# A change to a kernel

A Trainium2 kernel in raw Bass. Each change is traced through the code before it is run; then its result is given, and at the end why.

## The inputs

From the reference program:

~~~python
D_MODEL = 1024
BATCH = 1
SEQ = 256
DEPTH = 2
N_EVEN = (DEPTH + 1) // 2
N_ODD = DEPTH // 2
N_SUB = 3
RMS_EPS = 1e-6
FFN_RES = 0.5
D_FF = ((8 * D_MODEL // 3 + 127) // 128) * 128
POOL_WINDOWS = (2, 4, 8, 16)
POOL_GROUPS = len(POOL_WINDOWS)
POOL_DIM = D_MODEL // 2
POOL_GROUP_DIM = POOL_DIM // POOL_GROUPS
D_SSM = D_MODEL
SSD_HEADDIM = 64
SSD_HEADS = D_SSM // SSD_HEADDIM
SSD_GROUPS = 2
D_STATE = 128
CONV_K = 4
CONV_DIM = D_SSM + 2 * SSD_GROUPS * D_STATE
SSD_CHUNK = 128
IN_AB = POOL_DIM + D_SSM + CONV_DIM + SSD_HEADS
OUT_AB = POOL_DIM + D_SSM
MLA_HEADS = 16
QK_NOPE = 64
QK_ROPE = 32
V_DIM = 64
Q_LORA = 768
KV_LORA = 256
IN_MLA = Q_LORA + KV_LORA + QK_ROPE
ROPE_THETA = 10000.0
Q_BLOCK = 128
DEPTH_2 = 1
MEM_LEN = 256
HEAD_DIM = 64
N_HEADS = D_MODEL // HEAD_DIM
N_KV_GROUPS = 4
HEADS_PER_GROUP = N_HEADS // N_KV_GROUPS
CMP_BLOCK = 32
CMP_STRIDE = 16
SEL_BLOCK = 64
SEL_TOP_N = 16
WINDOW = 512
SEL_Q_CHUNK = 16
CONV_CH = D_MODEL
CONV_WIDTH = 31
def setup_inputs(seed=0):
    out = dict(first_inputs(seed))
    for name, value in second_inputs(seed + 1).items():
        if name != "x":
            out[name + "_2"] = value
    return out
def setup_inputs(seed=0):
    import zlib
    import numpy as np
    out = dict(_drawn_inputs(seed))
    spreads = {}
    factors = {'pool_scale': 6.117,
     'ssd_conv_b': 7.591,
     'ssd_d': 8.0,
     'ssd_norm_g': 4.305,
     'mla_q_norm_g': 8.0,
     'mla_kv_norm_g': 8.0,
     'norm_mix_g_2': 6.385,
     'conv_dw_b_2': 11.392,
     'conv_ln_g_2': 23.351,
     'conv_ln_b_2': 21.917,
     'cmp_pos_2': 3.568,
     'norm_x_g_2': 168.146,
     'norm_ffn_g_2': 11.502,
     'final_norm_g_2': 22.836}
    for name, (base, spread) in spreads.items():
        noise = np.random.default_rng([zlib.crc32(name.encode()), seed]).standard_normal(out[name].shape)
        drawn = base * np.exp(spread * noise) if base else spread * noise
        out[name] = __import__('jax').numpy.asarray(drawn.astype(out[name].dtype))
    for name, factor in factors.items():
        out[name] = (out[name] * factor).astype(out[name].dtype)
    return out
~~~

## The kernel

This version passes the check below. Parts that the changes do not touch are left out, as marked.

~~~python
from contextlib import ExitStack
import math
import numpy as np
import concourse.bass as bass
from concourse import mybir
F32 = mybir.dt.float32
F32R = mybir.dt.float32r
I32 = mybir.dt.int32
ALU = mybir.AluOpType
ACT = mybir.ActivationFunctionType
AX = mybir.AxisListType.X
P = 128
D = 1024
L = 256
QT = L // P
KT = D // P
FF = 2816
FT = FF // P
FG = FT // 2
# ... lines 20 to 22 left out
RING = 6
MODC = 512
N_MOD = 2 * 9 * D // MODC
HEADS = 16
N_CMP = (L - 32) // 16 + 1
COLS = [("c", 8), ("mod_b", 144), ("norm_g", 48), ("pool_scale", 4), ("conv_w", 48), ("conv_b", 12),
# ... lines 29 to 40 left out
COL, NCOL = offsets(COLS)
# ... lines 42 to 49 left out
def build(nc, a):
    n_stream = N_BLOCKS
    ctx = ExitStack()
    with ctx:
# ... lines 54 to 73 left out
        cols = sb("cols", [P, NCOL])
        small = sb("small", [P, NSML])
        cst = sb("cst", [P, NCST])
        modc = sb("modc", [P, 144])
# ... lines 78 to 82 left out
        same_lane = sb("same_lane", [P, 4, 32])
        mod_lanes, mod_sum = sb("mod_lanes", [P, 16]), sb("mod_sum", [P, 4])
# ... lines 85 to 90 left out
        ps = [ctx.enter_context(nc.psum_tensor(f"ps{i}", [P, 512], F32)) for i in range(8)]
        gate_dram = nc.dram_tensor("gate_scratch", [6, D], F32, kind="Internal").ap()
        u_dram = nc.dram_tensor("u_scratch", [HEADS, P, 384], F32, kind="Internal").ap()
        def col(name, i=0, n=1):
            return cols[:, COL[name][0] + i:COL[name][0] + i + n]
        def cs(name, lo=0, hi=None, rows=P):
            s, e = CST[name]
            return cst[0:rows, s + lo:(e if hi is None else s + hi)]
        def sm(name, lo=0, hi=None, rows=slice(0, P)):
# ... lines 100 to 111 left out
        V, A, T, G = Count("vector_steps"), Count("scalar_steps"), Count("tensor_steps"), Count("pool_steps")
# ... lines 113 to 122 left out
        mod_cols, mod_added = sem("mod_columns"), sem("mod_added")
        mod_swapped, mod_summed, mod_gathered = sem("mod_blocks_swapped"), sem("mod_lanes_summed"), sem("mod_lanes_gathered")
        mod_taken = sem("mod_sum_taken")
# ... lines 126 to 128 left out
        block = ctx.enter_context(nc.Block())
        E, VE, TE, GE = nc.scalar, nc.vector, nc.tensor, nc.gpsimd
        blocks = {"pe": 0, "hi": 0, "lo": 0}
# ... lines 132 to 150 left out
            def _(act):
                split_hi(act, h)
# ... lines 153 to 156 left out
                def _(dve):
                    split_lo(dve, h)
# ... lines 159 to 165 left out
                def _(dve):
                    split_lo(dve, h)
# ... lines 168 to 221 left out
        def _(pool):
# ... lines 223 to 235 left out
            GE.tensor_tensor(same_lane[:, :, :], lanes[0], lanes[1], ALU.add).then_inc(G.sem, G.up())
            for g in (2, 3):
                pool.wait_ge(G.sem, G.n)
                GE.tensor_tensor(same_lane[:, :, :], same_lane[:, :, :], lanes[g], ALU.add).then_inc(G.sem, G.up())
            pool.wait_ge(mod_landed[1][1], 16)
            pool.dma_start(small[:, :], a["small"]).then_inc(small_in.sem, small_in.up(16))
        PRE = 4
# ... lines 243 to 262 left out
        def mod_products(dve, c, ks, turns=PRE, first=False):
            for k in ks:
# ... lines 265 to 269 left out
                if k == 0:
                    if not first:
                        dve.wait_ge(mod_cols, turns)
                        if not isinstance(c, int) or c > turns:
                            dve.wait_ge(mod_swapped, c - turns)
# ... lines 275 to 279 left out
        def mod_turn(pe, c, first=False, place=0):
            pe.wait_ge(mod_step, c * 8 + 8)
            if not first:
                pe.wait_ge(mod_added, c)
            total = modp_first[c] if first else modp
            for j in range(4):
                at, wide = (32 * (4 * c + j), 32) if first else (place + 64 * j, 64)
                last = TE.matmul(ps[7][:, at:at + wide], total[:, j * P:(j + 1) * P], cs("ones", 0, wide), start=True, stop=True)
            last.then_inc(mod_cols, 1)
        def mod_fold(dve, c, turns):
            n = c - turns
            dve.wait_ge(mod_step, c * 8 + 8)
            VE.transpose(mod_swap, modp).then_inc(mod_swapped, 1)
            dve.wait_ge(mod_swapped, n + 1)
# ... lines 294 to 313 stand in the diff
            pool.wait_ge(mod_taken, n + 1)
            sl = slice(c * 4, c * 4 + 4) if isinstance(c, int) else bass.ds(c * 4, 4)
# ... lines 316 to 328 stand in the diff
                for half in range(2):
                    mod_load(act, half, c)
            act.wait_ge(first_in.sem, first_in.n)
            E.activation(cact[:, :], col("c", 0, 8), ACT.Silu).then_inc(A.sem, A.up())
# ... lines 333 to 357 left out
        def normalize(src, dst, src_ready, landed_first=None, scale_after=0):
            pooled = {}
            halves = (slice(0, 512), slice(512, 1024))
            for q in range(QT):
                @block.scalar
                def _(act):
# ... lines 364 to 366 left out
                    for f, fs in enumerate(halves):
                        act.wait_ge(V.sem, src_ready[q, f])
# ... lines 369 to 379 left out
            def _(dve):
# ... lines 381 to 387 left out
                for q in range(QT):
                    dve.wait_ge(G.sem, pooled[q])
                    for f, fs in enumerate(halves):
                        VE.tensor_scalar(dst(q)[:, fs], src(q)[:, fs], st[:, 16 + q:17 + q], None, ALU.mult).then_inc(V.sem, V.up())
# ... lines 392 to 404 left out
        def _(act):
            split_hi(act, 2)
        @block.vector
        def _(dve):
            for c in range(2, PRE):
                mod_products(dve, c, range(KT), first=True)
            split_lo(dve, 2)
        bias_at = bias_products()
        @block.tensor
        def _(pe):
# ... lines 415 to 421 left out
            mod_turn(pe, 3, first=True)
        @block.vector
        def _(dve):
            dve.wait_ge(mod_cols, PRE)
            VE.tensor_tensor(modc[:, 0:4 * PRE], ps[7][:, :].rearrange("p (a b) -> p a b", b=32)[:, :, 0], col("mod_b", 0, 4 * PRE), ALU.add).then_inc(mod_added, PRE)
        @block.scalar
        def _(act):
            for half in range(2):
# ... lines 430 to 437 stand in the diff
                fs = slice(f * 512, (f + 1) * 512)
                @block.scalar
                def _(act):
                    act.wait_ge(V.sem, ready[q, f])
                    if (q, f) == (0, 0):
                        act.wait_ge(A.sem, start)
                    E.activation(junk[:, 2 * q + f, :], src(q)[:, fs], ACT.Square, scale=1.0 / 32,
# ... lines 445 to 460 left out
            def _(act):
                act.wait_ge(G.sem, rooted[0])
                E.activation(rstd_diag[:, 0, :], ident, ACT.Copy, scale=st[:, 16:17]).then_inc(A.sem, A.up())
# ... lines 464 to 473 stand in the diff
                VE.tensor_scalar(rstd_diag[:, 1, :], ident, st[:, 17:18], None, ALU.mult).then_inc(V.sem, V.up())
            diag_at[1] = (V.n, A.n)
            return diag_at
        x_ready = {}
# ... lines 478 to 491 stand in the diff
            elif segs and segs[0] == (0, D):
                src = dst
            elif segs:
# ... lines 495 to 517 left out
                def _(dve):
                    dve.wait_ge(G.sem, G.n)
                    for q in range(QT):
                        for s, (b, e) in enumerate(segs):
                            i = q * n + s
                            VE.tensor_scalar(dst(q)[:, b:e], src(q)[:, b:e], st[:, 16 + i:17 + i], None, ALU.mult).then_inc(V.sem, V.up())
                        for f in range(2):
                            src_ready[q, f] = V.n
                src = dst
# ... lines 527 to 532 left out
            def in_bank(kt):
                if by_tokens:
                    place = in_bank_of[kt]
                else:
                    place = 4 + kt if kt < 4 else 6 + kt % 2
                return ps[place][:, 0:L]
            in_bank_of = (4, 5, 0, 1, 6, 7, 2, 3) if early == 4 else (2, 4, 0, 1, 6, 7, 5, 3)
            def transpose_tile(kt, qs):
                @block.tensor
                def _(pe):
                    if kt == 0 and qs[0] == 0:
                        keep_busy(ps[4], busy)
# ... lines 545 to 552 stand in the diff
                        pe.wait_ge(V.sem, added[(0, 1) if in_bank_of[kt] not in (2, 3) else (1, in_bank_of[kt] - 2)])
                    prior = kt - 2
# ... lines 555 to 559 left out
                    for q in qs:
                        if by_tokens:
                            pe.wait_ge(V.sem, diag_at[q][0])
                            pe.wait_ge(A.sem, diag_at[q][1])
                        else:
                            pe.wait_ge(V.sem, src_ready[q, kt // 4])
# ... lines 566 to 619 left out
                def _(dve):
                    dve.wait_ge(A.sem, hi_step[kt])
                    VE.tensor_tensor(lo2, src2, hi2.bitcast(F32), ALU.subtract).then_inc(V.sem, V.up())
                kt_ready[kt0 + kt] = kt_ready[kt0 + kt + 1] = (V.n, hi_step[kt])
# ... lines 624 to 639 stand in the diff
                for k in (kt, kt + 1):
# ... lines 641 to 649 left out
        def split_T(src, kt, n):
            @block.scalar
            def _(act):
# ... lines 653 to 655 left out
                E.activation(t_hi[:, kt:kt + n, :].rearrange("p a b -> p (a b)"), src, ACT.Copy).then_inc(A.sem, A.up())
            @block.vector
            def _(dve):
                dve.wait_ge(A.sem, A.n)
                VE.tensor_tensor(t_lo[:, kt:kt + n, :].rearrange("p a b -> p (a b)"), src,
                                   t_hi[:, kt:kt + n, :].rearrange("p a b -> p (a b)").bitcast(F32), ALU.subtract).then_inc(V.sem, V.up())
# ... lines 662 to 664 left out
        def gate_row(kind):
# ... lines 666 to 669 left out
            def _(pool):
                pool.wait_ge(mod_added, min(N_MOD, kind[0] // 4 + 2))
                pool.wait_ge(V.sem, V.n)
                GE.tensor_scalar(gcol[:, :], modc[:, kind[0]:kind[0] + 8], float(kind[1]), None, ALU.mult).then_inc(G.sem, G.up())
# ... lines 674 to 682 left out
        def rows_product(n_kt, width, kt0=0, kind=None, put_off=False, chained=False, tile_of=None):
# ... lines 684 to 691 left out
            h0 = blocks["pe"]
            hv_of[0] = hv
            for group in groups:
                blocks["pe"] += len(group)
                @block.tensor
                def _(pe):
# ... lines 698 to 702 left out
                    for q in range(QT):
                        qs = slice(q * P, (q + 1) * P)
# ... lines 705 to 734 left out
        def narrow_product(n, bank, ahead=0):
# ... lines 736 to 789 left out
        def columns_product(n_tiles, evac, chained=False, shift=0, tile_of=None, early_tiles=0, after=None):
            fresh = turned["at"] == (V.n, A.n)
            tile = tile_of or (lambda k: k)
            for pair in range(n_tiles // 2):
# ... lines 794 to 837 left out
                if after is not None:
                    after(pair, 1)
        def mod_first(c, place_free=False, halves=(0, 1)):
            @block.scalar
            def _(act):
                if not place_free:
                    act.wait_ge(V.sem, V.n)
                    act.wait_ge(T.sem, T.n)
# ... lines 846 to 861 stand in the diff
                split = KT // 2 if first and fresh else 0
                for k in range(split):
                    pe.wait_ge(V.sem, kt_ready[k][0])
                    pe.wait_ge(A.sem, kt_ready[k][1])
                    for j in (0, 2):
                        if k == 0:
                            pe.wait_ge(lo_done, h0 + j + 1)
                            if call > 0:
# ... lines 870 to 874 left out
                for t in range(2):
                    for which in range(2):
                        j = 2 * t + which
                        if not split or which == 1:
                            pe.wait_ge(lo_done, h0 + j + 1 + RING * i)
# ... lines 880 to 899 left out
                if last_body:
                    for q in range(QT):
                        qs = slice(q * P, (q + 1) * P)
                        for f, t in ((0, 0), (1, 0), (0, 1), (1, 1)) if q == 0 else ((0, 0), (0, 1), (1, 0), (1, 1)):
                            j = 4 + t
                            if q == 0 and f == 0:
                                pe.wait_ge(lo_done, h0 + j + 1 + RING * i)
# ... lines 907 to 916 left out
                for t in range(2):
# ... lines 918 to 920 left out
                    for q in range(QT):
                        qs = slice(q * P, (q + 1) * P)
# ... lines 923 to 950 left out
            def act_body(act, i, static, mod, more, owes):
                for t in range(2):
                    if wide and not (static and i == 0):
                        act.wait_ge(used, h0 + 2 * t + 1 + RING * i)
# ... lines 955 to 958 left out
                        act.wait_ge(used, h0 + 2 * t + 2 + RING * i)
# ... lines 960 to 967 left out
                    act.wait_ge(used, h0 + 2 * t + 2 + RING * i)
# ... lines 969 to 977 left out
            def wide_dve_body(dve, i, static):
                for t in range(2):
                    ga, gb = ps[4 + t], ps[6 + t]
                    dve.wait_ge(used, h0 + 2 * t + 1 + RING * i)
# ... lines 982 to 984 left out
                    dve.wait_ge(used, h0 + 2 * t + 2 + RING * i)
# ... lines 986 to 993 left out
                    if t == 1 and static and i == FG - 1 and residual is not None:
                        lo_owed.append(h0 + 3 + RING * (i + 1))
                    else:
                        lo_next(dve, i, 2 * t + 1, static)
                if not (static and i == FG - 1):
                    lo_next(dve, i, 4, static)
                    lo_next(dve, i, 5, static)
            def dve_body(dve, i, static, mod):
                if wide and not (static and i == 0):
# ... lines 1003 to 1011 stand in the diff
                    if mod is not None and t == 0 and not opening:
                        mod_products(dve, mod, range(4 * t + 2, 4 * t + 4), turns)
# ... lines 1014 to 1019 left out
                    if opening and t == 1:
# ... lines 1021 to 1046 stand in the diff
                        pe.wait_ge(V.sem, V0)
# ... lines 1048 to 1064 stand in the diff
                        with dve.Fori(lo, hi) as i:
                            dve_body(dve, i, False, mod_of(i))
                    else:
                        dve_body(dve, lo, True, mod_of(lo))
                if owing:
                    @block.gpsimd
# ... lines 1071 to 1109 stand in the diff
            for q in range(QT):
                for f in range(2):
                    @block.vector
                    def _(dve):
# ... lines 1114 to 1121 left out
                        if kind is not None:
# ... lines 1123 to 1126 left out
                            dve.wait_ge(V.sem, V.n)
                            VE.tensor_tensor(x[:, q, fs], x[:, q, fs], product[:, f, :], ALU.add).then_inc(V.sem, V.up())
# ... lines 1129 to 1135 stand in the diff
                before = A.n
                def gain_and_scale():
                    @block.vector
                    def _(dve):
# ... lines 1140 to 1142 left out
                        dve.wait_ge(mod_added, (max(sh, sc) + 8) // 4)
                        VE.scalar_tensor_tensor(out=sg[:, :], in0=modc[:, sc:sc + 8], scalar=1.0, in1=gain(0, 8),
                                                  op0=ALU.add, op1=ALU.mult).then_inc(V.sem, V.up())
# ... lines 1146 to 1152 stand in the diff
        def mod_at(layer, which):
            return layer * 72 + which * 8
        owed[0] = RING - 3
# ... lines 1156 to 1163 stand in the diff
        zT = ar(7268, KT, L)
# ... lines 1165 to 1169 left out
        state = ar(14984, D)
# ... lines 1171 to 1176 stand in the diff
            pool.wait_ge(T.sem, T.n)
# ... lines 1178 to 1180 left out
        gate_row((mod_at(0, 5), 1.0))
# ... lines 1182 to 1198 left out
            def _(act):
                act.wait_ge(V.sem, V.n)
                E.activation(dte, dtu, ACT.Exp).then_inc(A.sem, A.up())
                E.activation(alog, rowv[:, 16:32], ACT.Exp).then_inc(A.sem, A.up())
            @block.vector
            def _(dve):
                dve.wait_ge(A.sem, A.n)
                VE.tensor_scalar(dtu, dte, 1.0, None, ALU.add).then_inc(V.sem, V.up())
            @block.scalar
            def _(act):
                act.wait_ge(V.sem, V.n)
                E.activation(dtv, dtu, ACT.Ln).then_inc(A.sem, A.up())
# ... lines 1211 to 1260 left out
            def _(act):
                act.wait_ge(V.sem, tapped[pair])
                E.activation(xc[:, 2 * pair:2 * pair + 2, :], xc[:, 2 * pair:2 * pair + 2, :], ACT.Silu).then_inc(A.sem, A.up())
# ... lines 1264 to 1301 left out
            def _(act):
                act.wait_ge(V.sem, small_at["sums"])
                E.activation(dend, dend, ACT.Exp).then_inc(A.sem, A.up())
# ... lines 1305 to 1315 left out
            def _(act):
                act.wait_ge(T.sem, at)
                E.activation(btok[:, :, :].rearrange("p a b -> p (a b)"), ps[6][:, 0:2 * P], ACT.Copy).then_inc(A.sem, A.up())
# ... lines 1319 to 1344 left out
            def _(dve):
                dve.wait_ge(T.sem, at - 1)
                dve.wait_ge(A.sem, narrow_at)
                VE.tensor_copy(cbt, ps[7][:, :]).then_inc(V.sem, V.up())
            small_at["cb"] = V.n
            @block.scalar
            def _(act):
                act.wait_ge(T.sem, at)
                for g in range(2):
                    E.activation(state[:, g * 512:(g + 1) * 512], ps[2 + g][:, :], ACT.Copy).then_inc(A.sem, A.up())
# ... lines 1355 to 1357 left out
        for pair in range(8):
            bank = ps[4 + pair % 2]
            for half in range(2):
                h = blocks["pe"]
                blocks["pe"] += 1
                sl = h % RING
                @block.tensor
                def _(pe):
# ... lines 1366 to 1368 left out
                    for k in range(begun[0] if (pair, half) == (0, 0) else 0, KT):
# ... lines 1370 to 1373 left out
                        last = triple(bank[:, half * L:(half + 1) * L], t_hi[:, k, :], t_lo[:, k, :],
                                      w_hi[:, sl, ws], w_lo[:, sl, ws], True, k == 0, k == KT - 1)
# ... lines 1376 to 1379 left out
            if pair == 0:
# ... lines 1381 to 1386 stand in the diff
                step_sizes()
# ... lines 1388 to 1400 left out
        def _(act):
            act.dma_start(u_dram, u_keep[:, :].unsqueeze(1)
                          .to_broadcast([HEADS, P, 384])).then_inc(scratch.sem, scratch.up(16))
# ... lines 1404 to 1427 left out
        def z_half():
# ... lines 1429 to 1435 left out
            sl = h % RING
# ... lines 1437 to 1462 left out
        def place(n):
# ... lines 1464 to 1562 left out
            def _(act):
                act.wait_ge(V.sem, gated_at[quad])
                E.activation(zT[:, two, :], xc[:, two, :], ACT.Square).then_inc(A.sem, A.up())
# ... lines 1566 to 1616 left out
        wide, root = st[:, 52:56], st[:, 56:60]
        y_hi = {}
        def group_sums():
# ... lines 1620 to 1632 left out
            def _(dve):
                dve.wait_ge(T.sem, at)
                VE.tensor_scalar(wide, ps[7][:, :].rearrange("p (a b) -> p a b", b=P)[:, :, 0], 1.0 / 512, EPS, ALU.mult,
                                 ALU.add).then_inc(V.sem, V.up())
            at = V.n
            @block.gpsimd
            def _(pool):
                pool.wait_ge(V.sem, at)
                GE.tensor_tensor(root, wide, st[:, 60:61].to_broadcast([P, 4]), ALU.pow).then_inc(G.sem, G.up())
# ... lines 1642 to 1672 left out
                def _(dve):
                    dve.wait_ge(A.sem, y_hi[quad])
                    VE.tensor_tensor(t_lo[:, two, :], xc[:, two, :], t_hi[:, two, :].bitcast(F32), ALU.subtract).then_inc(V.sem, V.up())
                for k in (2 * quad, 2 * quad + 1):
                    kt_ready[k] = (V.n, y_hi[quad])
        between = [0]
        def beside():
            between[0] += 1
            if between[0] == 1:
                group_sums()
# ... lines 1683 to 1702 stand in the diff
        kf = ar(5120, QT, 1536)
# ... lines 1704 to 1711 left out
        rt = [ar(13520 + 256 * k, 256) for k in range(4)]
# ... lines 1713 to 1718 stand in the diff
            dve.wait_ge(A.sem, entered)
# ... lines 1720 to 1747 left out
        def _(act):
            act.wait_ge(V.sem, angles_at)
            E.activation(sinr, ang, ACT.Sin).then_inc(A.sem, A.up())
            E.activation(cosr, rnd, ACT.Sin).then_inc(A.sem, A.up())
        turns_at = A.n
        def rope(dve, src, q, heads, out1, out2):
            def wide(v):
# ... lines 1755 to 1757 left out
            VE.tensor_tensor(t[0], x1, wide(cosr), ALU.mult).then_inc(V.sem, V.up())
            VE.tensor_tensor(t[1], x2, wide(sinr), ALU.mult).then_inc(V.sem, V.up())
            VE.tensor_tensor(t[2], x2, wide(cosr), ALU.mult).then_inc(V.sem, V.up())
            VE.tensor_tensor(t[3], x1, wide(sinr), ALU.mult).then_inc(V.sem, V.up())
# ... lines 1762 to 1783 left out
            def _(act):
                act.wait_ge(used, done)
                E.activation(squared[:, i, :], ps[4 + i][:, :], ACT.Square).then_inc(A.sem, A.up())
# ... lines 1787 to 1789 left out
        def token_sums(pairs, bank, at, read=0):
# ... lines 1791 to 1804 left out
            def _(pool):
                pool.wait_ge(V.sem, at)
                GE.tensor_tensor(root, mean, st[:, 60:61].to_broadcast([P, 2]), ALU.pow).then_inc(G.sem, G.up())
# ... lines 1808 to 1818 left out
            def _(act):
                act.wait_ge(T.sem, at)
                E.activation(rows, bank, ACT.Copy).then_inc(A.sem, A.up())
            return A.n
        def scale_pair(i, rows, rows_at, slot):
            done = blocks["pe"]
            @block.vector
            def _(dve):
                dve.wait_ge(A.sem, rows_at)
                for t in range(2):
                    gain = col("kv_norm", t) if i == 0 else col("q_norm", 2 * i - 2 + t)
# ... lines 1830 to 1833 left out
            def _(act):
                act.wait_ge(V.sem, scaled)
                act.wait_ge(used, tiles_used[0] if i else done)
                E.activation(t_hi[:, slot:slot + 2, :].rearrange("p a b -> p (a b)"), latent[:, i, :], ACT.Copy).then_inc(A.sem, A.up())
# ... lines 1838 to 1860 left out
        def _(dve):
            dve.wait_ge(T.sem, kv_sums)
            VE.tensor_scalar(kv_mean, sums_of(ps[1], 0), 1.0 / 256, EPS, ALU.mult, ALU.add).then_inc(V.sem, V.up())
# ... lines 1864 to 1887 left out
        def _(pe):
            pe.wait_ge(V.sem, kt_ready[8][0])
        early_sums = token_sums((1, 2), ps[4], 0)
        @block.vector
        def _(dve):
            dve.wait_ge(T.sem, early_sums)
            VE.tensor_scalar(q_early, sums_of(ps[4], 0), 1.0 / 768, EPS, ALU.mult, ALU.add).then_inc(V.sem, V.up())
# ... lines 1895 to 1899 left out
        def kv_unit(part, q, f, last_unit):
            h = blocks["pe"]
            qs, fs = slice(q * P, (q + 1) * P), slice(f * 512, (f + 1) * 512)
# ... lines 1903 to 1922 left out
            def keep():
                @block.scalar
                def _(act):
# ... lines 1926 to 1929 left out
                    src = ps[2 * q + f][:, :].rearrange("p (h d) -> p h d", d=P)
                    h0 = 8 * part + 4 * f
# ... lines 1932 to 1967 left out
            def _(dve):
                dve.wait_ge(A.sem, kept)
                q3 = qm[:, q, :].rearrange("p (h d) -> p h d", d=96)
                rope(dve, q3[:, lo:hi, 64:96], q, hi - lo, q3[:, lo:hi, 64:80], q3[:, lo:hi, 80:96])
# ... lines 1972 to 1987 left out
        def q_unit(q, part, last_unit):
            h = blocks["pe"]
            qs = slice(q * P, (q + 1) * P)
# ... lines 1991 to 2033 left out
            def _(act):
                act.wait_ge(T.sem, prepped[h])
                E.activation(qk[0:96, h % 2, :], ps[4][0:96, :], ACT.Copy).then_inc(A.sem, A.up())
# ... lines 2037 to 2051 left out
        def softmax(h):
            sl = weights[h % 3]
            nm, sums = st[:, 20 + 4 * (h % 2):22 + 4 * (h % 2)], st[:, 32 + 2 * (h % 4):34 + 2 * (h % 4)]
# ... lines 2055 to 2069 left out
        def weigh(h):
            sl = weights[h % 3]
            sums, rinv = st[:, 32 + 2 * (h % 4):34 + 2 * (h % 4)], st[:, 40 + 2 * (h % 4):42 + 2 * (h % 4)]
# ... lines 2073 to 2080 left out
        def turn_weights(h):
            sl = weights[h % 3]
# ... lines 2083 to 2091 left out
            def _(act):
                act.wait_ge(T.sem, turned_p[h])
                E.activation(tmp[:, h % 2, 0:384], ps[6][:, 0:384], ACT.Copy).then_inc(A.sem, A.up())
# ... lines 2095 to 2111 left out
            def _(act):
                act.wait_ge(T.sem, valued[j])
                act.wait_ge(used, done)
                E.activation(t_hi[:, slot, :], ps[7][:, 0:L], ACT.Copy).then_inc(A.sem, A.up())
            hi_at = A.n
            @block.vector
            def _(dve):
                dve.wait_ge(A.sem, hi_at)
                VE.tensor_tensor(t_lo[:, slot, :], ps[7][:, 0:L], t_hi[:, slot, :].bitcast(F32), ALU.subtract).then_inc(V.sem, V.up())
            mixed[j] = V.n
            kt_ready[slot] = (V.n, hi_at)
        def out_unit(k, q, parts=(0, 1)):
            h = blocks["pe"]
            s, slot, qs = h % RING, mixed_slot[k], slice(q * P, (q + 1) * P)
# ... lines 2126 to 2174 left out
        add_residual((mod_at(1, 5), 1.0))
        norm_x(lambda k, n: col("norm_g", 40 + k, n), (mod_at(1, 6), mod_at(1, 7)), busy=12)
        first_gain = ar(0, D)
        def load_gain(dst, gain):
            @block.gpsimd
            def _(pool):
                pool.wait_ge(V.sem, V.n)
                pool.wait_ge(A.sem, A.n)
                pool.wait_ge(T.sem, T.n)
# ... lines 2184 to 2190 stand in the diff
                def _(act):
# ... lines 2192 to 2249 left out
        narrow_product(48, ps[2], ahead=4)
# ... lines 2251 to 2279 left out
            def _(dve):
                dve.wait_ge(A.sem, A.n)
                VE.tensor_tensor(cin[:, pair, 30:286], bank[:, 0:L], s, ALU.mult).then_inc(V.sem, V.up())
# ... lines 2283 to 2309 left out
        def _(pool):
            pool.wait_ge(V.sem, V.n)
            pool.wait_ge(A.sem, A.n)
            GE.memset(act_s[:, :, :], 0.0).then_inc(G.sem, G.up())
        def evac_cmp_in(pair, bank):
# ... lines 2315 to 2317 left out
            def _(act):
                act.wait_ge(T.sem, T.n)
                act.wait_ge(used, blocks["pe"])
                for half in range(2):
                    src = b3[64 * half:64 * half + 64]
# ... lines 2323 to 2353 left out
        for kind in range(2):
            src, zk = cmp_in[kind], zc_of[kind]
# ... lines 2356 to 2410 left out
        def fill_half():
# ... lines 2412 to 2420 left out
            sl = h % RING
# ... lines 2422 to 2455 left out
                def _(act):
                    split_hi(act, ahead)
# ... lines 2458 to 2463 left out
                def _(dve):
                    split_lo(dve, ahead)
        @block.tensor
        def _(pe):
            keep_busy(ps[6], 7)
            pe.wait_ge(A.sem, kcmp_at[0])
# ... lines 2470 to 2505 left out
        def _(act):
            act.wait_ge(V.sem, V.n)
            E.activation(pn, pn, ACT.Exp).then_inc(A.sem, A.up())
# ... lines 2509 to 2631 left out
            def _(act):
                act.wait_ge(T.sem, turned_n[n])
                E.activation(tmp[:, n % 2, 0:3 * P], ps[4 + n % 2][:, 0:3 * P], ACT.Copy).then_inc(A.sem, A.up())
# ... lines 2635 to 2656 left out
            def _(act):
                act.wait_ge(T.sem, pv_done[4 * pr + 3])
                E.activation(qT[:, pr, :], ps[6 + pr % 2][:, 0:L], ACT.Copy).then_inc(A.sem, A.up())
# ... lines 2660 to 2676 left out
            def _(dve):
                dve.wait_ge(T.sem, sums_done[0])
                VE.tensor_scalar(mean, sum_bank(0)[:, 0:L], 1.0 / D, None, ALU.mult).then_inc(V.sem, V.up())
# ... lines 2680 to 2690 left out
            def _(act):
                act.wait_ge(V.sem, at)
                E.activation(by_pair(square, pr), by_pair(cv, pr), ACT.Square).then_inc(A.sem, A.up())
# ... lines 2694 to 2707 left out
            def _(dve):
                dve.wait_ge(T.sem, at)
                VE.tensor_scalar(wide, sum_bank(1)[:, 0:QT * P].rearrange("p (a b) -> p a b", b=P)[:, :, 0], 1.0 / D, EPS, ALU.mult, ALU.add).then_inc(V.sem, V.up())
# ... lines 2711 to 2713 left out
            def _(pool):
                pool.wait_ge(V.sem, at)
                GE.tensor_tensor(root, wide, st[:, 60:62], ALU.pow).then_inc(G.sem, G.up())
# ... lines 2717 to 2731 left out
            def _(dve):
                dve.wait_ge(T.sem, at)
                VE.tensor_copy(rstd, bank[:, L:2 * L]).then_inc(V.sem, V.up())
# ... lines 2735 to 2786 left out
            def _(act):
                act.wait_ge(A.sem, exp_done[N_PASS - 1])
                E.activation(st[:, 20:21], st[:, 20:21], ACT.Silu).then_inc(A.sem, A.up())
# ... lines 2790 to 2824 left out
                def _(act):
                    E.activation(by_pair(v, pr), by_pair(v, pr), ACT.Sigmoid).then_inc(A.sem, A.up())
                if v is gattn:
                    @block.vector
                    def _(dve):
                        dve.wait_ge(A.sem, A.n)
                        VE.tensor_tensor(by_pair(gattn, pr), by_pair(gattn, pr), by_pair(qT, pr), ALU.mult).then_inc(V.sem, V.up())
# ... lines 2832 to 2875 left out
                def _(dve):
                    dve.wait_ge(A.sem, y_hi[pr])
                    VE.tensor_tensor(t_lo[:, to, :], gattn[:, two, :], t_hi[:, to, :].bitcast(F32), ALU.subtract).then_inc(V.sem, V.up())
# ... lines 2879 to 2908 left out
        def _(pe):
            pe.wait_ge(later.sem, later.n)
# ... lines 2911 to 2994 left out
        def x_scores(h):
# ... lines 2996 to 3007 left out
            nm, sums, rinv = (st[:, at + 2 * (h % 2):at + 2 * (h % 2) + 2] for at in (20, 32, 40))
# ... lines 3009 to 3046 left out
            def _(act):
                act.wait_ge(T.sem, x_turned[h])
                E.activation(tmp[:, h % 2, :], ps[7][:, :], ACT.Copy).then_inc(A.sem, A.up())
# ... lines 3050 to 3088 left out
        def x_out(ks):
            h0 = blocks["pe"]
            blocks["pe"] += len(ks)
            @block.tensor
            def _(pe):
                for q in range(QT):
                    qs = slice(q * P, (q + 1) * P)
# ... lines 3096 to 3098 left out
                    for f in range(2):
                        fs = slice(f * 512, (f + 1) * 512)
                        for i, k in enumerate(ks):
                            slot, s = x_slot(k), (h0 + i) % RING
                            if (q, f) == (0, 0):
                                pe.wait_ge(lo_done, h0 + i + 1)
# ... lines 3105 to 3128 left out
        hv_of[0] = 2
# ... lines 3130 to 3136 stand in the diff
            for q in range(QT):
# ... lines 3138 to 3142 left out
_NAMES = ("x c positions mod_w mod_b norm_g ffn_w13 ffn_w2 ab_w_in pool_w pool_scale ssd_conv_w ssd_conv_b "
# ... lines 3144 to 3238 left out
def kernel(**inputs):
# ... lines 3240 to 3242 left out
    mod = i["mod_w"].reshape(2, 2, 4, P, 18, MODC).transpose(0, 4, 1, 3, 2, 5).reshape(N_MOD, 2, P, 4 * MODC)
# ... lines 3244 to 3258 left out
~~~

## The check

Each version is built for the chip and then run in the instruction-level simulator with its race detector on. The run must end, and the outputs must be finite and agree with the reference within bounds. A version can fail by a data race, a semaphore race, a deadlock, NaN or inf, wrong values, a read of memory that it has not written, or a refusal by the build. The simulator fills memory that was never written with NaN and refuses most reads of bytes that still belong to an earlier tile.

## Change 1, to the kernel above

~~~diff
--- before.py
+++ after.py
@@ -294,20 +294,20 @@
             if not isinstance(n, int) or n:
                 dve.wait_ge(mod_gathered, n)
             VE.tensor_reduce(mod_lanes[:, :], mod_swap.rearrange("p (b r) -> p b r", r=32), AX, ALU.add).then_inc(mod_summed, 1)
-        def mod_gather(pe, c, turns):
+        def mod_gather(pe, c, turns, place=0):
             n = c - turns
             pe.wait_ge(mod_summed, n + 1)
             pe.wait_ge(mod_added, c)
-            TE.matmul(ps[7][:, 0:16], same_lane[:, :, :].rearrange("p a b -> p (a b)"), mod_lanes[:, :],
+            TE.matmul(ps[7][:, place:place + 16], same_lane[:, :, :].rearrange("p a b -> p (a b)"), mod_lanes[:, :],
                       start=True, stop=True).then_inc(mod_gathered, 1)
-        def mod_take(act, c, turns):
+        def mod_take(act, c, turns, place=0):
             n = c - turns
             act.wait_ge(mod_gathered, n + 1)
             if not isinstance(n, int) or n:
                 act.wait_ge(mod_added, c)
             for g in range(4):
                 rows = slice(32 * g, 32 * g + 32)
-                last = E.activation(mod_sum[rows, :], ps[7][rows, g:16:4], ACT.Copy)
+                last = E.activation(mod_sum[rows, :], ps[7][rows, place + g:place + 16:4], ACT.Copy)
             last.then_inc(mod_taken, 1)
         def mod_place(pool, c, turns):
             n = c - turns
@@ -316,13 +316,16 @@
             bl = slice(COL["mod_b"][0] + c * 4, COL["mod_b"][0] + c * 4 + 4) if isinstance(c, int) \
                 else bass.ds(c * 4 + COL["mod_b"][0], 4)
             GE.tensor_tensor(modc[:, sl], mod_sum[:, :], cols[:, bl], ALU.add).then_inc(mod_added, 1)
-        def mod_add(dve, c, turns, place=0):
-            dve.wait_ge(mod_cols, turns + 1)
-            sl = slice(c * 4, c * 4 + 4) if isinstance(c, int) else bass.ds(c * 4, 4)
-            bl = slice(COL["mod_b"][0] + c * 4, COL["mod_b"][0] + c * 4 + 4) if isinstance(c, int) \
-                else bass.ds(c * 4 + COL["mod_b"][0], 4)
-            sums = ps[7][:, place:place + 256].rearrange("p (a b) -> p a b", b=64)[:, :, 0]
-            VE.tensor_tensor(modc[:, sl], sums, cols[:, bl], ALU.add).then_inc(mod_added, 1)
+        def mod_finish(c, place):
+            @block.tensor
+            def _(pe):
+                mod_gather(pe, c, PRE, place)
+            @block.scalar
+            def _(act):
+                mod_take(act, c, PRE, place)
+            @block.gpsimd
+            def _(pool):
+                mod_place(pool, c, PRE)
         @block.scalar
         def _(act):
             for c in range(3):
@@ -430,8 +433,7 @@
                 mod_load(act, half, PRE, extra=8 * PRE)
         rstd_diag = ar(XN - 256, QT, P)
         junk = ar(XN, 2 * QT, 512)
-        turns_at = {PRE + FG - 1: PRE, PRE + FG: PRE + 1, PRE + 2 * FG: PRE + 2}
-        def squares(src, ready, late_mod=None):
+        def squares(src, ready):
             pooled, rooted, diag_at = {}, {}, {}
             start = A.n
             def square(q, f):
@@ -464,10 +466,6 @@
             diag_at[0] = (ready[0, 1], A.n)
             square(1, 1)
             root(1)
-            if late_mod is not None:
-                @block.vector
-                def _(dve):
-                    mod_products(dve, late_mod, (6, 7), turns_at[late_mod])
             @block.vector
             def _(dve):
                 dve.wait_ge(G.sem, rooted[1])
@@ -478,14 +476,14 @@
         kt_ready = {}
         turned = {"at": (0, 0)}
         def turn(src, n_kt, segs=None, scale=None, shift=None, kt0=0, dst=None, ready=None, done=False, mods_before=0, early=4,
-                 columns=None, late_mod=None, late_load=False, busy=0,
+                 columns=None, busy=0,
                  after_squares=None):
             src_ready = ready or {(q, f): V.n for q in range(QT) for f in range(2)}
             by_tokens = bool(segs) and segs[0] == (0, D) and not done
             entry = (V.n, A.n)
             if by_tokens:
                 added = dict(src_ready)
-                diag_at = squares(src, src_ready, late_mod)
+                diag_at = squares(src, src_ready)
                 if after_squares is not None:
                     after_squares()
                     kept_before = A.n
@@ -545,8 +543,6 @@
                         pe.wait_ge(A.sem, entry[1])
                     if after_squares is not None and in_bank_of[kt] == 5 and qs[0] == 0:
                         pe.wait_ge(A.sem, kept_before)
-                    if late_mod is not None and kt == 5 and qs[0] == 1:
-                        pe.wait_ge(mod_added, late_mod + 1)
                     if mods_before and kt == (5 if by_tokens else 3) and qs[0] == 0:
                         pe.wait_ge(mod_added, mods_before)
                     if by_tokens and qs[0] == 0:
@@ -624,16 +620,6 @@
             if by_tokens:
                 for kt in range(n_kt):
                     transpose_tile(kt, (0,))
-                if late_mod is not None:
-                    @block.tensor
-                    def _(pe):
-                        pe.wait_ge(V.sem, added[QT - 1, 1])
-                        mod_turn(pe, late_mod, place=L)
-                    @block.vector
-                    def _(dve):
-                        mod_add(dve, late_mod, turns_at[late_mod], place=L)
-                    if late_load:
-                        mod_first(late_mod + 1, place_free=True, halves=(1,))
             if columns is not None:
                 columns_at = columns()
             for kt in range(0, n_kt, 2):
@@ -846,16 +832,15 @@
                     act.wait_ge(used, blocks["pe"])
                 for half in halves:
                     mod_load(act, half, c)
-        def ffn(call, n_mod, mod0, residual, next_mod=None):
+        def ffn(call, mod_bodies, mod0, residual, load_on=False):
             h0 = blocks["pe"]
             assert blocks["hi"] == h0 + RING
             hb = 2 * FG * call
             A0, V0 = A.n, V.n
             fresh = turned["at"] == (V.n, A.n)
-            late_mod = n_mod == FG
-            wide = n_mod == 0
+            wide = not mod_bodies
             sb0 = 2 * (FG - 1) * (call - 3)
-            turns = (PRE, PRE + 2, PRE + 3, None, None)[call]
+            turns = PRE
             def slot(j):
                 return (h0 + j) % RING
             def pe_body(pe, i, first, last_body, owes):
@@ -1003,9 +988,9 @@
                     wide_dve_body(dve, i, static)
                     return
                 opening = static and i == 0
+                late = static and i == FG - 1
                 for t in range(2):
-                    closing = t == 1 and static and i == FG - 1
-                    if mod is not None and not opening and not closing:
+                    if mod is not None and not opening:
                         mod_products(dve, mod, range(4 * t, 4 * t + 2), turns)
                     if not (opening and t == 1):
                         lo_next(dve, i, 2 * t, static)
@@ -1021,26 +1006,30 @@
                         lo_next(dve, i, 2, static)
                     if mod is not None and opening:
                         mod_products(dve, mod, range(4 * t, 4 * t + 4), turns)
-                    if mod is not None and closing:
-                        mod_products(dve, mod, range(4 * t, 4 * t + 2), turns)
-                    elif mod is not None and t == 1 and not opening:
+                    if mod is not None and t == 1 and not opening:
                         mod_products(dve, mod, range(4 * t + 2, 4 * t + 4), turns)
                     if t == 1 and static and i == FG - 1 and residual is not None:
                         lo_owed.append(h0 + 3 + RING * (i + 1))
                     else:
                         lo_next(dve, i, 2 * t + 1, static)
-                late = static and i == FG - 1
                 if not late:
                     lo_next(dve, i, 4, static)
-                if mod is not None and not (late and late_mod):
+                if mod is not None:
                     mod_fold(dve, mod, turns)
                 if not late:
                     lo_next(dve, i, 5, static)
+            def with_mod(i):
+                return i - mod_bodies[0] + mod0
             def owed_of(i):
-                return i + mod0 - 1
-            def emit(lo, hi, mod_of):
+                return with_mod(i) - 1
+            def emit(lo, hi):
                 loop = hi - lo > 1
-                owing = 0 < lo and n_mod and lo <= n_mod
+                mod = mod_bodies and lo >= mod_bodies[0]
+                owing = mod_bodies and lo > mod_bodies[0] or call == 2 and lo == 0
+                def mod_of(i):
+                    return with_mod(i) if mod else None
+                def owed_by(i):
+                    return None if not owing else mod0 - 1 if lo == 0 else owed_of(i)
                 @block.tensor
                 def _(pe):
                     if lo == 0 and not fresh:
@@ -1048,17 +1037,17 @@
                         pe.wait_ge(A.sem, A0)
                     if loop:
                         with pe.Fori(lo, hi) as i:
-                            pe_body(pe, i, False, False, owed_of(i) if owing else None)
+                            pe_body(pe, i, False, False, owed_by(i))
                     else:
-                        pe_body(pe, lo, lo == 0, lo == FG - 1, owed_of(lo) if owing else None)
+                        pe_body(pe, lo, lo == 0, lo == FG - 1, owed_by(lo))
                 @block.scalar
                 def _(act):
                     if loop:
                         with act.Fori(lo, hi) as i:
-                            act_body(act, i, False, mod_of(i), True, owed_of(i) if owing else None)
+                            act_body(act, i, False, mod_of(i), True, owed_by(i))
                     else:
                         m = mod_of(lo)
-                        act_body(act, lo, True, m, m is not None and lo + 1 < n_mod, owed_of(lo) if owing else None)
+                        act_body(act, lo, True, m, m is not None and (lo + 1 < FG or load_on), owed_by(lo))
                 @block.vector
                 def _(dve):
                     if loop:
@@ -1071,39 +1060,21 @@
                     def _(pool):
                         if loop:
                             with pool.Fori(lo, hi) as i:
-                                mod_place(pool, owed_of(i), turns)
+                                mod_place(pool, owed_by(i), turns)
                         else:
-                            mod_place(pool, owed_of(lo), turns)
-            def with_mod(i):
-                return i + mod0
-            def no_mod(i):
-                return None
-            if n_mod:
-                blocks["hi"] = h0 + RING
-                emit(0, 1, with_mod)
-                if n_mod == FG:
-                    emit(1, FG - 1, with_mod)
-                    if residual is not None:
-                        gate_row(residual)
-                    emit(FG - 1, FG, with_mod)
-                else:
-                    emit(1, n_mod - 1, with_mod)
-                    emit(n_mod - 1, n_mod, with_mod)
-                    for i in range(n_mod, FG):
-                        if i == FG - 1 and residual is not None:
-                            gate_row(residual)
-                        emit(i, i + 1, no_mod)
-            else:
-                emit(0, 1, no_mod)
-                emit(1, FG - 1, no_mod)
-                if residual is not None:
-                    gate_row(residual)
-                emit(FG - 1, FG, no_mod)
+                            mod_place(pool, owed_by(lo), turns)
+            loop_at = 2 if mod_bodies and mod_bodies[0] else 1
+            for i in range(loop_at):
+                if i == 0 and mod_bodies:
+                    blocks["hi"] = h0 + RING
+                emit(i, i + 1)
+            emit(loop_at, FG - 1)
+            if residual is not None:
+                gate_row(residual)
+            emit(FG - 1, FG)
             blocks["pe"] = h0 + FG * RING
             blocks["hi"] = min(n_stream, h0 + FG * RING + RING - 2)
             owed[0] = 2
-            if next_mod is not None:
-                mod_first(next_mod, place_free=True, halves=(0,) if late_mod else (0, 1))
             add_residual(residual)
         acc_step = {}
         def add_residual(kind):
@@ -1129,7 +1100,7 @@
                         else:
                             VE.tensor_tensor(x[:, q, fs], x[:, q, fs], ps[2 * q + f][:, :], ALU.add).then_inc(V.sem, V.up())
                         x_ready[q, f] = V.n
-        def norm_x(gain, mods=None, ready=None, mods_before=0, early=4, late_mod=None, late_load=False, busy=0,
+        def norm_x(gain, mods=None, ready=None, mods_before=0, early=4, busy=0,
                    after_squares=None):
             if mods is not None:
                 sh, sc = mods
@@ -1146,7 +1117,7 @@
                     return V.n
                 turn(lambda q: x[:, q, :], KT, [(0, D)], lambda k: sg[:, k:k + 1], lambda k: modc[:, sh + k:sh + k + 1],
                      dst=lambda q: ar(XN, QT, D)[:, q, :], ready=ready or dict(x_ready), done=ready is not None,
-                     mods_before=mods_before, early=early, columns=gain_and_scale, late_mod=late_mod, late_load=late_load, busy=busy)
+                     mods_before=mods_before, early=early, columns=gain_and_scale, busy=busy)
             else:
                 turn(lambda q: x[:, q, :], KT, [(0, D)], lambda k: gain(k, 1), None,
                      dst=lambda q: ar(XN, QT, D)[:, q, :], ready=dict(x_ready), early=early, busy=busy, after_squares=after_squares)
@@ -1156,8 +1127,8 @@
         norm_x(lambda k, n: col("norm_g", k, n), (mod_at(0, 0), mod_at(0, 1)), ready=first_norm, mods_before=PRE)
         bias_keep(bias_at)
         turned["at"] = (V.n, A.n)
-        ffn(0, FG, PRE, (mod_at(0, 2), 0.5))
-        norm_x(lambda k, n: col("norm_g", 8 + k, n), (mod_at(0, 3), mod_at(0, 4)), early=2, late_mod=PRE + FG - 1, busy=7)
+        ffn(0, range(FG), PRE, (mod_at(0, 2), 0.5))
+        norm_x(lambda k, n: col("norm_g", 8 + k, n), (mod_at(0, 3), mod_at(0, 4)), early=2, busy=7)
         xb = ar(0, 12, 259)
         xc = ar(3108, 12, L)
         up = ar(6180, 4, 272)
@@ -1171,6 +1142,7 @@
         btok = ar(16008, 2, P)
         dcol = ar(16264, KT)
         narrow_product(16, ps[2], ahead=4)
+        mod_finish(PRE + FG - 1, L)
         narrow_at, dt_read = A.n, [0]
         @block.gpsimd
         def _(pool):
@@ -1381,6 +1353,7 @@
                 @block.tensor
                 def _(pe):
                     pe.wait_ge(A.sem, narrow_at)
+                    pe.wait_ge(mod_taken, FG)
                     for q in range(QT):
                         last = TE.transpose(ps[7][:, q * 16:(q + 1) * 16], tmp[0:16, 0, q * P:(q + 1) * P], ident[0:16, 0:16])
                     last.then_inc(T.sem, T.up())
@@ -1683,20 +1656,24 @@
             if between[0] == 2:
                 group_scale()
                 mod_first(PRE + FG)
-            if between[0] in (7, 8, 9):
+            if between[0] in (6, 7, 8, 9):
                 @block.vector
                 def _(dve):
-                    mod_products(dve, PRE + FG, range(2 * between[0] - 14, 2 * between[0] - 12), turns_at[PRE + FG])
+                    mod_products(dve, PRE + FG, range(2 * between[0] - 12, 2 * between[0] - 10), PRE)
+                    if between[0] == 9:
+                        mod_fold(dve, PRE + FG, PRE)
+            if between[0] == 10:
+                mod_finish(PRE + FG, 0)
         turned["at"] = (V.n, A.n)
         meanwhile.append(beside)
         rows_product(12, D, kind=(mod_at(0, 5), 1.0), put_off=True, tile_of=lambda k: 8 + k if k < 4 else k - 4)
         meanwhile.clear()
-        mod_first(PRE + FG + 1, place_free=True, halves=(0,))
+        mod_first(PRE + FG + 1, place_free=True)
         add_residual((mod_at(0, 5), 1.0))
-        norm_x(lambda k, n: col("norm_g", 16 + k, n), (mod_at(0, 6), mod_at(0, 7)), late_mod=PRE + FG, late_load=True, busy=4)
-        ffn(1, FG, PRE + FG + 1, (mod_at(0, 8), 0.5), next_mod=PRE + 2 * FG + 1)
-        norm_x(lambda k, n: col("norm_g", 24 + k, n), (mod_at(1, 0), mod_at(1, 1)), late_mod=PRE + 2 * FG, late_load=True, busy=7)
-        ffn(2, N_MOD - PRE - 2 * FG - 1, PRE + 2 * FG + 1, (mod_at(1, 2), 0.5))
+        norm_x(lambda k, n: col("norm_g", 16 + k, n), (mod_at(0, 6), mod_at(0, 7)), busy=4)
+        ffn(1, range(1, FG), PRE + FG + 1, (mod_at(0, 8), 0.5), load_on=True)
+        norm_x(lambda k, n: col("norm_g", 24 + k, n), (mod_at(1, 0), mod_at(1, 1)), busy=7)
+        ffn(2, range(1, FG), PRE + 2 * FG, (mod_at(1, 2), 0.5))
         norm_x(lambda k, n: col("norm_g", 32 + k, n), (mod_at(1, 3), mod_at(1, 4)), early=2, busy=7)
         squared = ar(0, 4, 512)
         qm = ar(2048, QT, 1536)
@@ -1713,6 +1690,7 @@
         kv_mean, kv_root, q_early, q_mean, q_root = (st[:, 48 + 2 * k:50 + 2 * k] for k in range(5))
         entered = A.n
         narrow_product(32, ps[2], ahead=4)
+        mod_finish(N_MOD - 1, L)
         narrow_at = A.n
         @block.vector
         def _(dve):
@@ -2184,7 +2162,7 @@
                 pool.wait_ge(used, blocks["pe"])
                 pool.dma_start(dst, a[gain][0:1, :].to_broadcast([P, D])).then_inc(later.sem, later.up(16))
         load_gain(first_gain, "g_first")
-        ffn(3, 0, 0, (mod_at(1, 8), 0.5))
+        ffn(3, (), 0, (mod_at(1, 8), 0.5))
         def norm_rows(row):
             for q in range(QT):
                 @block.scalar
@@ -3130,7 +3108,7 @@
         add_residual(None)
         norm_x(lambda k, n: col("nffn", k, n))
         load_gain(grow[:, :], "g_last")
-        ffn(4, 0, 0, None)
+        ffn(4, (), 0, None)
         norm_rows(grow)
         @block.sync
         def _(sp):
~~~

### Trace

1. Hunks in order.
- `mod_gather`, `mod_take`: gain `place`, a column offset in `ps[7]`.
- `mod_add` goes; `mod_finish(c, place)` emits gather (PE), take (ACT), place (Pool).
- `turns_at` and `late_mod` leave `squares`, `turn`, `norm_x`, with a PE wait on `mod_added`, a `mod_turn` and a late half load.
- `ffn`: `n_mod` becomes `mod_bodies`, `turns` is always `PRE`, the last body folds, call 2 body 0 takes an owed chunk, `load_on` loads one more.
- Main line: `mod_finish(PRE + FG - 1, L)` after the SSD narrow product; `pe.wait_ge(mod_taken, FG)` before the `ps[7]` transposes; `beside` does chunk 15 at calls 6 to 10; calls 1 and 2 use `range(1, FG)`; `mod_finish(N_MOD - 1, L)` after the MLA narrow product.

2. Chunk coverage. FG = 11, N_MOD = 2\*9\*1024/512 = 36, PRE = 4. Call 0 has bodies 0..10, chunks 4..14. `beside` does 15. Call 1 has bodies 1..10 with mod0 = 16, so 16..25. Call 2 has bodies 1..10 with mod0 = 26, so 26..35. Every chunk occurs once, in ascending order.

3. Placement. `owing` needs `lo > mod_bodies[0]`. Call 0: bodies 1..10 owe 4..13; `mod_finish` does 14. Call 1: body 1 owes nothing (1 > 1 is false), the loop 2..9 owes 16..23, body 10 owes 24. Call 2: body 0 owes `mod0 - 1` = 25, body 1 nothing, bodies 2..9 owe 26..33, body 10 owes 34, and `mod_finish` does 35. `mod_added` starts at 4 and rises once per chunk to 36. Gather c waits for `mod_added` at c, which the preceding chunk supplies.

4. Do the other counters agree with turns = 4? `mod_cols` receives only the four first turns, and `mod_products` waits for 4. For c = 15 it waits for `mod_swapped` at 11; chunks 4..14 make 11 folds. For c = 16 it waits for 12, chunk 15's fold. `mod_summed`, `mod_gathered` and `mod_taken` count n = c - 4 likewise. The old offsets PRE + 2 and PRE + 3 compensated for chunks through `mod_turn`; none bypasses the fold now. The counts agree.

5. Products in `beside`. Call 6 gives `range(0, 2)`, 7 gives (2, 4), 8 gives (4, 6), 9 gives (6, 8), followed by the fold, which waits for `mod_step` at 15\*8+8 = 128. Call 10 runs gather, take, place. Does call 10 happen? The norm after it waits for `(56 + 8) // 4` = 16 in `mod_added`, so absence would hang. The call site in `rows_product(12, ...)` is left out; 12 tiles leave room for ten calls, but no printed line closes it.

6. Waits for gates and shifts. Norm before SSD: (32+8)//4 = 10, available 14. Gate 40: 12, available. Gate 64 in call 1: 18; chunk 17 is placed in the loop before body 10. Norm (72, 80): 22, and chunk 24 is placed in call 1. Gate 88 in call 2: 24. Norm (96, 104): 28, available 35. None of these depends on a finish emitted later in the same queues.

7. Gather 14 into `ps[7]` columns 256..271. The norm's early=2 list puts kt = 5 in `ps[7]`, read by ACT. A PE write beside such a read in the bank is a collision, as the Trainium skill's PSUM page states. The gather follows the narrow product on PE, a contraction over all eight k tiles; `kt_ready[...] = (V.n, hi_step[kt])` are the counts after those reads. The narrow product's own waits are left out. Its operands are exactly the `t_hi`, `t_lo` made by those reads, so it must await them.

8. After gather 14, PE next enters `ps[7]` at the step-size transposes. The added `pe.wait_ge(mod_taken, FG)` needs 11; chunk 14 has n = 10 and its take makes 11. Pair 0's products write `ps[4]`. The wait closes the overlap, and it cannot cycle: the take is emitted earlier and needs only gather 14, itself earlier on PE.

9. Gather 35 has no such added wait. Who enters `ps[7]` next? The latent products use `ps[4 + i]`, i = 0..3, read by the `squared` activations; the fourth pair reaches `ps[7]`. By two tiles per pair it uses weight blocks 6 and 7 after the narrow one. RING is 6, so the high split of block 6 reuses a slot and is issued on ACT after the first of these blocks is used; it is likely emitted with that block, after `mod_finish`, and so behind `mod_take` in ACT's queue. ScalarE is strict FIFO, and the product's `lo_done` wait follows from that split's completion. The exact lines are left out, so the split's place in ACT's queue is likely, not shown.

10. Gather 15 into `ps[7]` columns 0..15 at `beside` call 10. `group_sums` uses `ps[7]` at call 1 and DVE reads it there. The gather waits for `mod_summed` at 12, incremented after call 9's fold, behind that read on DVE. `add_residual` reads `ps[2 * q + f]`, banks 0..3. The next norm puts kt = 5 in `ps[7]`; PE first waits for `diag_at`, whose ACT count follows the take on ACT. Gather 13 before the earlier norm is held the same way, so dropping the `late_mod` waits uncovers nothing.

11. Call 2 body 0: gather 25 enters `ps[7]` while the early=4 norm used that bank for kt = 5. Within `pe_body` the spot of the `owes` gather is left out. The early split section covers k < 4 only; the complete products need `kt_ready[5]`. If the gather stands beyond those, reads are finished. This is the least certain spot; no printed line shows it too early.

12. Loads. Call 1's last body has m = 25 and `load_on`, so `more` is true and chunk 26 loads; call 2 body 1 consumes it. Call 0's and call 2's last bodies load nothing (15 comes from `mod_first`, 35 is last). Chunk 16's two halves follow products 0..7 of chunk 15 in program order, all on DVE before the residual. The buffers stayed live across norms before: half 1 for the late products and half 0 preloaded.

13. Last-body fold. It waits for `mod_gathered` at n, chunk 24's gather in that body for call 1. `lo_next` 4 and 5 are skipped there, and `lo_owed` is paid later, so PE needs nothing printed after the fold. Removing `closing` yields products 4, 5 then 6, 7, still eight. Body 0 without a mod chunk passes `mod` None, and every use is guarded. For the empty tuple, `mod_bodies and ...` is falsy and `wide` is true, as calls 3 and 4 require.

14. Operands. `ps[7][rows, place + g:place + 16:4]` has 4 columns in each 32-partition group, matching `mod_sum[rows, :]`; Pool touches only SBUF. `i - mod_bodies[0] + mod0` on a loop index resembles the earlier register arithmetic.

15. Weighing. Counts, chunk order and gate waits agree throughout. Residual risk is a bank 7 overlap in call 2 body 0 or the MLA section, and the unseen number of `beside` calls. The riskiest printed access is the SSD transpose over `ps[7]`, closed by `pe.wait_ge(mod_taken, FG)`. The forecast is a pass.

Verdict before the run: it passes the check (chance of passing: 77 in 100).

### Result

The version passed the check. It also gave the right result on a Trainium2 chip.

## Why change 1 passed

A near version failed with a data race:

~~~text
PsumBankConflict: PSUM bank conflict (core 0): PE WRITE(ps7) and the earlier Activation READ(ps7) both use PSUM bank 7, partitions 0-31, and nothing orders them: the earlier instruction is Activation instruction #215 and engine PE is only synchronized with Activation instructions through #214.
Prior Instruction I-2058 : ACT Activation wait:S[mod_added]>=14 out=[dt.float32@mod_sum_set:[[4, 32], [1, 4]]] in=[dt.float32@ps7_set+256:[[512, 32], [4, 4]], 0, 1, 0] func=ActivationFunctionType.Copy 
[cut]
~~~

From that version to this one:

~~~diff
--- before.py
+++ after.py
@@ -1354,4 +1354,5 @@
                 def _(pe):
                     pe.wait_ge(A.sem, narrow_at)
+                    pe.wait_ge(mod_taken, FG)
                     for q in range(QT):
                         last = TE.transpose(ps[7][:, q * 16:(q + 1) * 16], tmp[0:16, 0, q * P:(q + 1) * P], ident[0:16, 0:16])
~~~

The easiest place to break is `ps[7]` after `mod_finish(PRE + FG - 1, L)`. The gather for chunk 14 writes columns 256 to 271. `mod_take` then reads them on ScalarE, and the step-size `TE.transpose(ps[7][:, q * 16:(q + 1) * 16], ...)` writes the same bank from TensorE.

`pe.wait_ge(A.sem, narrow_at)` does not cover that read: the take ends in `last.then_inc(mod_taken, 1)` and never counts in `A`. The added `pe.wait_ge(mod_taken, FG)` does. Chunk 14 has n = 10, so its take is the eleventh, and FG is 11.

The near version lacks only this line. Its message names a PE write to ps7 against the Activation read I-2058, which waits `S[mod_added]>=14`, reads `ps7_set+256` and writes `mod_sum`. That is chunk 14's take. The PE write carries no id; it is likely the transposes, since the wait was added there.

The rule is in the message and in the Trainium skill's PSUM page: two engines must not access one bank in one 32-partition quadrant at once, even at different columns.

The trace in hindsight. Step 8 decided it: it found the transposes over the unread sums and closed them with the wait for 11, which the near run bears out.

Step 12 gives a wrong reason in "follow products 0..7 of chunk 15 in program order, all on DVE": the products are on DVE, but `mod_first` issues the loads under `@block.scalar`, and `place_free=True` skips its waits. The order still holds, by another route: chunk 15's `mod_take` stands ahead of these loads on ScalarE and waits for `mod_gathered` at 12, whose gather waits for chunk 15's fold, behind the last product.

Steps 5, 7, 9 and 11 rested on left-out lines: the `beside` call sites, the narrow product's waits, the weight-block ring and the spot of the `owes` gather. The pass settles these doubts for the simulator, and the chip run gave right values. The recounted chunk, turn and `mod_added` numbers hold.

To carry over. When a short matmul and its ScalarE read are moved into a PSUM bank that TensorE soon rewrites, check that the rewrite waits on the semaphore that this read increments, with the count recomputed, or on a count that follows from this read; a wait on the engine's general counter misses a read that does not count there and comes after the counted instruction.
